# A change to a kernel

A Trainium2 kernel in Tile. Each change is traced through the code before it is run; then its result is given, and at the end why.

## The inputs

From the reference program:

~~~python
D_MODEL = 2048
BATCH = 1
SEQ = 512
DEPTH = 1
CHUNK = 64
LEFT_CHUNKS = 8
BAND = LEFT_CHUNKS + 1
MIX_WIDTH = D_MODEL
ATTN_WIDTH = MIX_WIDTH // 2
POOL_WIDTH = MIX_WIDTH - ATTN_WIDTH
HEAD_DIM = 128
N_HEADS = ATTN_WIDTH // HEAD_DIM
REL_CLIP = 128
POOL_WINDOWS = (2, 4, 8, 16)
N_POOL_GROUPS = len(POOL_WINDOWS)
POOL_GROUP = POOL_WIDTH // N_POOL_GROUPS
IN_WIDTH = 3 * ATTN_WIDTH + POOL_WIDTH
D_FF = 5632
CONV_WIDTH = 3
NORM_EPS = 1e-6
kernel_name = "hybrid_chunked_attn_multiscale_pool_convffn"
_drawn_inputs = setup_inputs
def setup_inputs(seed: int = 0) -> dict:
    key = jax.random.key(seed)
    ks = jax.random.split(key, 16)
    f32 = jnp.float32
    nrm = lambda k, shape, s: jax.random.normal(k, shape, f32) * s
    gain = lambda k, n: 1.0 + 0.02 * jax.random.normal(k, (DEPTH, n), f32)
    return {
        "x": nrm(ks[0], (BATCH, SEQ, D_MODEL), 1.0),
        "pre_mix_g": gain(ks[1], D_MODEL),
        "w_in": nrm(ks[2], (DEPTH, D_MODEL, IN_WIDTH), D_MODEL ** -0.5),
        "rel_bias": nrm(ks[3], (DEPTH, N_HEADS, 2 * REL_CLIP + 1), 0.1),
        "pool_w": nrm(ks[4], (DEPTH, N_POOL_GROUPS, POOL_GROUP, POOL_GROUP), POOL_GROUP ** -0.5),
        "pool_scale": gain(ks[5], POOL_WIDTH),
        "w_o": nrm(ks[6], (DEPTH, MIX_WIDTH, D_MODEL), MIX_WIDTH ** -0.5),
        "post_mix_g": gain(ks[7], D_MODEL),
        "pre_ffn_g": gain(ks[8], D_MODEL),
        "w_up": nrm(ks[9], (DEPTH, D_MODEL, 2 * D_FF), D_MODEL ** -0.5),
        "conv_w": nrm(ks[10], (DEPTH, CONV_WIDTH, 2 * D_FF), CONV_WIDTH ** -0.5),
        "conv_b": nrm(ks[11], (DEPTH, 2 * D_FF), 0.01),
        "w_down": nrm(ks[12], (DEPTH, D_FF, D_MODEL), D_FF ** -0.5),
        "post_ffn_g": gain(ks[13], D_MODEL),
    }
def setup_inputs(seed=0):
    import zlib
    import numpy as np
    out = dict(_drawn_inputs(seed))
    spreads = {}
    factors = {'pre_mix_g': 3.249,
     'rel_bias': 5.425,
     'pool_scale': 3.342,
     'post_mix_g': 3.428,
     'pre_ffn_g': 3.434,
     'conv_b': 6.831,
     'post_ffn_g': 4.813}
    for name, (base, spread) in spreads.items():
        noise = np.random.default_rng([zlib.crc32(name.encode()), seed]).standard_normal(out[name].shape)
        drawn = base * np.exp(spread * noise) if base else spread * noise
        out[name] = __import__('jax').numpy.asarray(drawn.astype(out[name].dtype))
    for name, factor in factors.items():
        out[name] = (out[name] * factor).astype(out[name].dtype)
    return out
~~~

## The kernel

This version passes the check below. Parts that the changes do not touch are left out, as marked.

~~~python
# ... lines 1 to 5 stand in the diff
from concourse._compat import with_exitstack
from concourse.masks import make_identity
F32 = mybir.dt.float32
F32R = mybir.dt.float32r
AF = mybir.ActivationFunctionType
ALU = mybir.AluOpType
AX = mybir.AxisListType
P = 128
S = 512
D = 2048
NT = S // P
KD = D // P
CHUNK = 64
HEADS = 8
DH = 128
ATTN = HEADS * DH
WINDOWS = (2, 4, 8, 16)
F = 5632
KF = F // P
EPS = 1e-6
WARM = 9
NU = KF // 2
PLAIN = 1
CU = 4
AHEAD = 3
SCALE = 1.0 / math.sqrt(DH)
PAD = 16
WIDE = S + 64
V_PREMIX = 0
V_PREFFN = V_PREMIX + KD
# ... lines 36 to 42 left out
class Weights:
    def __init__(self, specs, load, made, ahead, raws):
        self.specs, self.load, self.made, self.ahead, self.tiles, self.used = specs, load, made, ahead, [], 0
        self.limit, self.raws, self.loaded = len(specs), raws, []
    def prefetch(self, n=None):
        self.prefetch_to(self.used + (self.ahead if n is None else n))
    def prefetch_to(self, upto):
        upto = min(self.limit, upto)
        while len(self.tiles) < upto:
            while len(self.loaded) < min(self.limit, len(self.tiles) + 1 + self.raws):
                self.loaded.append(self.load(*self.specs[len(self.loaded)]))
            self.tiles.append(self.made(*self.loaded[len(self.tiles)]))
    def get(self, name, ahead=None):
        assert self.specs[self.used][0] == name, (self.specs[self.used][0], name)
        self.used += 1
        self.prefetch(0)
        self.prefetch(ahead)
        tile_, self.tiles[self.used - 1] = self.tiles[self.used - 1], None
        return tile_
@with_exitstack
def encoder_layer(ctx: ExitStack, tc: tile.TileContext, x, xT, vecs, rel, post_mix, post_ffn,
                  w_qk, w_v, w_u, pool_w, w_o, w_up, w_down, out):
    nc = tc.nc
    ctx.enter_context(tc.manual_schedule(engines={mybir.EngineType.PE}))
    const = ctx.enter_context(tc.tile_pool(name="const", bufs=1))
    phase = ctx.enter_context(ExitStack())
    big = phase.enter_context(tc.tile_pool(name="big", bufs=1))
    mixing = ctx.enter_context(ExitStack())
    psum = ctx.enter_context(tc.tile_pool(name="psum", bufs=8, space=bass.MemoryType.PSUM))
    dram = ctx.enter_context(tc.tile_pool(name="dram", bufs=1, space=bass.MemoryType.DRAM))
    def place(pool, n):
        pool.tile([P, n // 4], F32, tag="place", bufs=1, name="place")
    place(const, 96)
    def bank(name):
# ... lines 77 to 82 stand in the diff
        return big.tile([P, 1024], F32R, tag="w4", bufs=8, name=name)
    vec = const.tile([P, V_ALL], F32, name="vec")
    nc.sync.dma_start(vec[:, :V_CONV], vecs[:, :V_CONV])
    ident = const.tile([P, P], F32, name="ident")
    make_identity(nc, ident)
    ones = const.tile([P, 1], F32, name="ones")
    nc.vector.memset(ones, 1.0)
    early = const.tile([P, P], F32, name="early")
    nc.vector.memset(early, 0.0)
    table = const.tile([P, 1], F32, name="table")
    nc.scalar.activation(table, ones, AF.Copy)
    mhalf = const.tile([P, NT], F32, name="mhalf")
    nc.vector.memset(mhalf, -0.5)
    idle = bank("idle")
    for _ in range(WARM):
        nc.tensor.matmul(idle[:, :P], early, early, start=True, stop=True)
    def col(v, i):
        return vec[:, v + i:v + i + 1]
    def split(hi, lo, src, scale=None):
        if scale is None:
            rounded = nc.scalar.activation(hi, src, AF.Copy)
            rest = nc.vector.tensor_sub(lo, src, f32(hi))
        else:
            rounded = nc.scalar.activation(hi, src, AF.Copy, scale=scale)
            rest = nc.vector.scalar_tensor_tensor(lo, src, scale, f32(hi), op0=ALU.mult, op1=ALU.subtract)
        split.last, split.rest = rounded.ins, rest.ins
        return rounded.ins
    def load_w(name, src, a, b):
        n = a * b
        raw = raw4(name + "r")
        flat_ = len(src.shape) == 2
        load_w.last = nc.sync.dma_start(
            raw[:, :n] if flat_ else raw[:, :n].rearrange("p (a b) -> p a b", a=a), src).ins
        return name, raw, n, a
    def round_w(name, raw, n, a):
        hi, lo = w4(name + "h"), w4(name + "l")
        split(hi[:, :n], lo[:, :n], raw[:, :n])
        return tuple(v[:, :n].rearrange("p (a b) -> p a b", a=a) for v in (hi, lo))
    def mm3(ps, l, r, first, last, onto=False):
        nc.tensor.matmul(ps, l[0], r[0], start=first, stop=False, skip_group_check=onto)
        low = ps if len(r[1].shape) == 2 else ps.rearrange("p (a b) -> p a b", a=2)
        nc.tensor.matmul(low, l[0], r[1], start=False, stop=False, skip_group_check=onto)
        nc.tensor.matmul(ps, l[1], r[0], start=False, stop=last, skip_group_check=onto)
    def mm2(ps, w, pairs, fresh, turned):
        def wide(kb, last):
            nc.tensor.matmul(ps, w[0][:, kb], pairs[kb][0], start=fresh and not kb, stop=last,
                             skip_group_check=not fresh)
        def narrow(kb, last):
            pair, hi = pairs[kb]
            sl = slice(hi * pair.shape[-1] // 2, (hi + 1) * pair.shape[-1] // 2)
            nc.tensor.matmul(ps[:, sl], w[1][:, kb], pair[:, sl], start=False, stop=last,
                             skip_group_check=not fresh)
        n = len(pairs)
        for step, at in ((narrow, 0), (wide, 1)) if turned else ((wide, 0), (narrow, 1)):
# ... lines 137 to 139 left out
        return big.tile([P, 2, a, b], F32R, tag="hT", bufs=4, name=name)
# ... lines 141 to 163 left out
    def rstd(r, ssq):
        nc.vector.tensor_scalar(r, ssq, 1.0 / D, EPS, op0=ALU.mult, op1=ALU.add)
# ... lines 166 to 169 left out
    def qk_specs(h):
        return [[(f"{what}{h}_{i}", w_qk[h, n, i], 8, P) for i in range(2)] for n, what in enumerate("qk")]
# ... lines 172 to 183 left out
    def wo_specs(i, cc):
        whole = wo_sum[i][cc] if i in wo_sum else wo_block(cc, *{1: (0, 0), 2: (1, 0), 3: (1, 1)}[i])
        parts = [slice(2 * k, 2 * k + 2) for k in range(4)]
        return [(f"wo{i}_{cc}_{k}", whole[:, sl, :], 2, 512)
                for k, sl in enumerate(parts)]
# ... lines 189 to 214 left out
    def sums_in_dram():
        def pace():
            v = const.tile([P, 1], F32, tag="pace", bufs=4, name="pace")
            with tc.issue_after(split.rest):
                nc.vector.memset(v, 0.0)
            return nc.gpsimd.memset(v, 1.0).ins
        def copy(dest, source):
            if more_sums.paced:
                with tc.issue_after(pace()):
                    nc.gpsimd.dma_start(dest, source)
                return
            with tc.issue_after(load_w.last):
                nc.sync.dma_start(dest, source)
        def add(dest, source):
            with tc.issue_after(pace()) if more_sums.paced else nullcontext():
                nc.gpsimd.dma_start(dest, source, accum_op=ALU.add)
        def wo_step(step, i, at):
            for cc in range(2):
                source = wo_block(cc, *at) if type(at) is tuple else wo_sum[at][cc]
                for k in range(2):
                    sl = slice(4 * k, 4 * k + 4)
                    step(wo_sum[i][cc][:, sl, :], source[:, sl, :])
                    yield
        for step, i, at in ((copy, 5, (0, 0)), (add, 5, (0, 1)), (copy, 6, 5), (add, 6, (1, 1)),
                            (copy, 7, (1, 1)), (add, 7, (0, 1)), (copy, 4, 6), (add, 4, (1, 0))):
            yield from wo_step(step, i, at)
        for step, i, at in ((copy, 5, (0, 0)), (add, 5, (0, 1)), (copy, 7, (1, 1)), (copy, 6, 5),
                            (add, 7, (0, 1)), (add, 6, (1, 1)), (copy, 4, 6), (add, 4, (1, 0))):
            for cc in range(2):
                step(first_sum[i][cc], first_block(cc, *at) if type(at) is tuple else first_sum[at][cc])
                yield
# ... lines 246 to 253 left out
    T = S // 2
    hsum, early_x, mixing_w = (ctx.enter_context(ExitStack()) for _ in range(3))
    place(hsum.enter_context(tc.tile_pool(name="place_ph", bufs=1, side="right")), 224)
    ph = hsum.enter_context(tc.tile_pool(name="ph", bufs=1, side="right", reuse_waits="tile"))
    px = early_x.enter_context(tc.tile_pool(name="px", bufs=1, reuse_waits="tile"))
# ... lines 259 to 266 left out
    for kb in range(KD):
        i, o = divmod(kb, 8)
        nc.sync.dma_start(xt[kb // 4][:, kb % 4, :], xT[kb * P:(kb + 1) * P, :])
        for n, what in enumerate("qk"):
            if kb in chunks:
                raw, hi, lo = first[f"{what}0_{i}"]
                sl = slice(o * P, (o + chunks[kb]) * P)
                nc.sync.dma_start(raw[:, sl], w_qk[0, n, i][:, sl])
                split(hi[:, sl], lo[:, sl], raw[:, sl])
        last_split = split(*g_split(hT, kb), xt[kb // 4][:, kb % 4, :].rearrange("p (a b) -> p a b", a=2),
# ... lines 277 to 290 left out
    def v_steps(i, ps):
        for n, c in enumerate(VORDER[i]):
            w = weights.get(f"v{i}_{c}", 2 if (i, n) == (1, 0) else None)
            if not i:
                pairs.prefetch(3 - FIRST_PART + weights.used)
            for j in range(2):
# ... lines 297 to 299 left out
                if j and not i:
                    pairs.prefetch(3 - FIRST_PART + weights.used)
                yield
# ... lines 303 to 308 left out
    def scaled(q):
        for kb in range(4 * q, 4 * q + 4):
            v = xt[q][:, kb % 4, :]
            with tc.issue_after(last_split):
# ... lines 313 to 319 left out
            yield
    differences = []
    def x_sums():
        for i in range(2):
            yield from scaled(2 + i)
            yield from scaled(i)
            a11, a21, a12, a22 = (xt[2 * k + i][:, :, t * T:(t + 1) * T] for k in range(2) for t in range(2))
            def keep(n, v):
                split(*(ms[n][:, 4 * i:4 * i + 4, p, :] for p in range(2)), v)
            nc.vector.tensor_sub(a22, a22, a21)
            keep(5, a22)
            nc.vector.tensor_sub(a21, a11, a21)
            differences.append(a21)
            nc.vector.scalar_tensor_tensor(a11, a22, -1.0, a11, op0=ALU.mult, op1=ALU.subtract)
            keep(6, a11)
            nc.vector.scalar_tensor_tensor(a12, a11, -1.0, a12, op0=ALU.mult, op1=ALU.subtract)
            keep(3, a12)
            yield
    class Pairs:
        RAW, AHEAD = 8, 4
        def __init__(self):
# ... lines 341 to 343 left out
            order = [(k, i) for _, k, i in sorted((7 * k + at, k, i) for k in range(n) for i, at in place_of.items())]
            self.order = begin + [at for at in order if at not in begin]
            self.order.insert(-2, (None, None))
            self.raw, self.made, self.loaded, self.used = {}, [], 0, 0
        def load(self, k, i):
            def raw(what, tile_, m, kh):
                load_w.last = nc.sync.dma_start(tile_, w_qk[k + 1, m, kh]).ins
                self.raw[k, what] = tile_
            if i == 1:
                raw("x", raw4("wx") if not k else p0.tile([P, 1024], F32, tag="wx", bufs=3, name="wx"), 0, 0)
                raw("w", raw4("ww"), 1, 0)
            elif i == 2:
                raw("z", raw4("wz"), 0, 1)
            elif i == 5:
                raw("y", raw4("wy") if k else p0.tile([P, 1024], F32, tag="wx", bufs=3, name="wy"), 1, 1)
        def make(self, k, i):
            if k is None:
                weights.prefetch_to(FIRST_PART + 1)
                self.made.append(None)
                return
            x, w, y, z = (self.raw.get((k, what)) for what in "xwyz")
            hi, lo = w4("wfh"), w4("wfl")
            split(hi, lo, {3: y, 7: y, 2: z}.get(i, x))
# ... lines 367 to 374 left out
            self.made.append(tuple(v.rearrange("p (a b) -> p a b", a=8) for v in (hi, lo)))
        def prefetch(self, n):
            if n <= 0:
                return
            while self.loaded < min(len(self.order), self.used + n + self.RAW - self.AHEAD):
                self.load(*self.order[self.loaded])
                self.loaded += 1
            while len(self.made) < min(len(self.order), self.used + n):
                self.make(*self.order[len(self.made)])
            over = self.used + n - len(self.order)
            if over > 0:
                weights.prefetch_to(FIRST_PART + 1 + over)
        def get(self):
            while self.order[self.used][0] is None:
                self.used += 1
            self.used += 1
            self.prefetch(self.AHEAD)
            v, self.made[self.used - 1] = self.made[self.used - 1], None
            return v
# ... lines 394 to 396 left out
    for n, _ in enumerate(v_steps(0, psv)):
# ... lines 398 to 401 left out
        if n == 9:
            for i, v in enumerate(differences):
                split(*(hT[i][:, :, at, :] for at in AT[1]), v)
            early_x.close()
            p0 = mixing_w.enter_context(tc.tile_pool(name="p0", bufs=1, reuse_waits="tile"))
# ... lines 407 to 426 left out
    def qk_tile(tag, n, bufs=1):
# ... lines 428 to 430 left out
    def qk_product(k, i):
        w = pairs.get()
# ... lines 433 to 462 left out
    def restore():
        for i in range(2):
            v = p0.tile([P, 1024], F32, tag="wx", bufs=3, name=f"xr{i}").rearrange("p (a b) -> p a b", a=4)
            nc.sync.dma_start(v, xT[4 * i * P:4 * (i + 1) * P, T:].rearrange("(a p) n -> p a n", p=P))
            for a in range(4):
                split(*g_half(hT, 4 * i + a, 1), v[:, a, :], col(V_PREMIX, 4 * i + a))
    steps, state = None, {}
    for k, i in [at for at in pairs.order if at[0] is not None]:
# ... lines 471 to 477 left out
        if (k, i) == pairs.order[2]:
            spread1()
        if (k, i) == (pairs.n - 1, 7):
# ... lines 481 to 484 left out
            restore.last = nc.sync.dma_start(state["bias", 0], rel[0]).ins
# ... lines 486 to 489 left out
    acc = mixing.enter_context(tc.tile_pool(name="acc", bufs=1, reuse_waits="tile"))
# ... lines 491 to 493 left out
    with tc.tile_pool(name="p1", bufs=2, reuse_waits="tile") as p1:
# ... lines 495 to 497 left out
        for g, w in enumerate(WINDOWS):
# ... lines 499 to 501 left out
        for tag, bufs in (("u", 1), ("us", 2)):
# ... lines 503 to 513 left out
        def project(name, between=None):
            ps = bank(name)
            for i in range(2):
                if i and between:
                    between()
                w = weights.get(f"{name}_{i}")
# ... lines 520 to 523 left out
        def load_bias(h):
            state["bias", h] = t512("bias", bufs=2)
            with tc.issue_after(restore.last):
                nc.sync.dma_start(state["bias", h], rel[h])
        def load_z(h):
            state["z", h] = p1.tile([P, 2, S], F32, tag="zq", bufs=1, name="zq")
            with tc.issue_after(load_w.last if h == 1 else restore.last):
                nc.sync.dma_start(state["z", h], zqk[h])
        def ready_head(h):
            v = state.pop(("z", h))
            with tc.issue_after(split.rest):
                nc.vector.tensor_mul(v, v, RR)
            pair = [p1.tile([P, 2, S], F32R, tag="qk" + p, bufs=1, name="qk" + p) for p in "hl"]
            split(*pair, v)
# ... lines 538 to 544 left out
        def v_ready():
            vh, vl = state["v"]
            for t in range(NT):
                with tc.issue_after(split.last):
                    split(vh[:, t, :], vl[:, t, :], f32(vl)[:, t, :], rt[:, t:t + 1])
        def scores(h):
            (q, k), bias = state.pop(("qk", h)), state.pop(("bias", h))
            with tc.issue_after(split.rest):
# ... lines 553 to 559 left out
            for t in range(NT):
                n, ps = (t + 1) * P, products[t]
                s = t512("s", bufs=4)
                nc.vector.scalar_tensor_tensor(s[:, :n], ps[:, :n], SCALE, bias[:, S - n:],
                                               op0=ALU.mult, op1=ALU.add)
# ... lines 565 to 574 left out
        def turn(h):
# ... lines 576 to 582 left out
            for k in range(NT):
                n, at = S - k * P, PT_AT[k] + k * P - PT_Q[k]
                split(pth[:, at:at + n], ptl[:, at:at + n], pts[k])
# ... lines 586 to 592 left out
        def pool_keep(g, j, ps):
# ... lines 594 to 608 left out
            nc.vector.scalar_tensor_tensor(d[:, PAD:], cur[:, 2 * PAD:], 1.0 / w, u[:, 2 * PAD:],
                                           op0=ALU.mult, op1=ALU.subtract)
            hi, lo = t512(f"dh{j}", F32R, 1), t512(f"dl{j}", F32R, 1)
            split(hi, lo, d)
            state["pool", g, j] = hi, lo
        def pool_mix(g, keep_):
            w = weights.get(f"pm{g}")
# ... lines 616 to 687 left out
        def wo_left(name, k, t, tiles=None):
# ... lines 689 to 691 left out
            parts = tiles
            for i, v in enumerate(half(k, t)):
                split(*(w[:, 4 * i:4 * i + 4, :] for w in parts), v)
            return parts
        ready_tiles, step = {}, [0]
        def ready_step():
            n, step[0] = step[0], step[0] + 1
            for b, (at, j) in enumerate(ready_parts):
# ... lines 700 to 704 left out
                elif n == begin + 5:
                    v, hi = ready_tiles[b]
                    split(hi, v.bitcast(F32R), v)
# ... lines 708 to 713 left out
        def wo_product(i, cc, left, between=None):
            at = 2 * cc + (4 if i in (2, 5, 3) else 0)
            ps = wo_banks[at:at + 2]
            for q in range(4):
                w = weights.get(f"wo{i}_{cc}_{q}")
# ... lines 719 to 728 left out
        a11 = wo_left("a11", 0, 0)
        pool_keep(3, 1, u7)
        ps1 = [wo_product(1, cc, a11) for cc in range(2)]
        pool_mix(3, keep_mix)
        a12 = wo_left("a12", 1, 0)
    x2d = [dram.tile([P, D], F32, name=f"x2d{t}") for t in range(2, NT)]
    place(ctx.enter_context(tc.tile_pool(name="place", bufs=1, side="right")), 224)
    summed = ctx.enter_context(ExitStack())
    sums_pool = summed.enter_context(tc.tile_pool(name="ps", bufs=1, side="right", reuse_waits="tile"))
    p3 = mixing.enter_context(tc.tile_pool(name="p3", bufs=1, reuse_waits="tile"))
    def h8(n, name, dt=F32):
        return sums_pool.tile([P, 2048], dt, tag=f"h{n}", name=name)
    if True:
        y11, y12, y21, y22 = (h8(n, f"y{at}").rearrange("p (a b) -> p a b", a=2)
                              for n, at in enumerate((11, 12, 21, 22)))
# ... lines 744 to 771 left out
        for cc in range(2):
            add_out(y11, cc, wo_product(2, cc, a12))
        for v, w in zip(half(0, 0), half(0, 1)):
            nc.vector.scalar_tensor_tensor(v, v, -1.0, w, op0=ALU.mult, op1=ALU.subtract)
# ... lines 776 to 781 left out
        for v, w in zip(half(1, 0), half(0, 0)):
            nc.vector.scalar_tensor_tensor(v, v, -1.0, w, op0=ALU.mult, op1=ALU.subtract)
# ... lines 784 to 786 left out
        for v, w in zip(half(0, 0), half(1, 1)):
            nc.vector.scalar_tensor_tensor(v, v, -1.0, w, op0=ALU.mult, op1=ALU.subtract)
        s3 = wo_left("s3", 0, 0)
        a22 = wo_left("a22", 1, 1, [acc8(f"a22{p}", "A", F32R).rearrange("p (a b) -> p a b", a=8) for p in "hl"])
# ... lines 791 to 795 left out
        def norm(t0):
            r = rm[:, t0:t0 + 2, :]
            nc.vector.reduce_sum(r[:, :, 0], ssq[:, t0:t0 + 2, :], axis=AX.X)
            nc.vector.tensor_scalar(r[:, :, 0], r[:, :, 0], 1.0 / D, EPS, op0=ALU.mult, op1=ALU.add)
# ... lines 800 to 805 left out
        def x2(t0, y, l, cs):
            for t in range(2):
                v = xn[t0 + t][:, l * D // 2 + cs.start:l * D // 2 + cs.stop]
                nc.vector.scalar_tensor_tensor(v, y[:, t, cs], rm[:, t0 + t, l:l + 1], v, op0=ALU.mult, op1=ALU.add)
        def keep_x(t0, behind=None):
            for t in range(t0, t0 + 2):
                for l in range(2):
                    with tc.issue_after(behind) if behind else nullcontext():
                        square(xn[t][:, l * D // 2:(l + 1) * D // 2], ssq2[:, t, l:l + 1])
                nc.sync.dma_start(x2d[t - 2] if t >= 2 else out[t * P:(t + 1) * P, :], xn[t])
        def norm_x(t0):
            r = rn[:, t0:t0 + 2]
            nc.vector.reduce_sum(r, ssq2[:, t0:t0 + 2, :], axis=AX.X)
            nc.vector.tensor_scalar(r, r, 1.0 / D, EPS, op0=ALU.mult, op1=ALU.add)
            nc.gpsimd.tensor_tensor(r, r, mhalf[:, :2], op=ALU.pow)
        hn, wholes = {}, {}
        def quarter(k, t, i):
            return tuple(hT[2 * k + i][:, :, at, :] for at in AT[t])
        def turn_back(t0, pair, ps):
# ... lines 825 to 834 left out
            if pair % 2:
                i = pair // 2 % 2
                split(*quarter(pair // 4, t0 // 2, i), v[:, 4 * i:4 * i + 4, :])
# ... lines 838 to 850 left out
        for t in range(2):
            hn[t] = h8(t, f"hn{t}")
            for l in range(2):
                cs = slice(l * D // 2, (l + 1) * D // 2)
                nc.scalar.activation(hn[t][:, cs], xn[t][:, cs], AF.Copy, scale=rn[:, t:t + 1])
        wholes[0, 0] = whole_tile(h8(5, "a11"))
        for cc in range(2):
            add_out(y22, cc, wo_product(7, cc, s3))
        for t in range(2):
            square(y22[:, t, :], ssq[:, 2 + t, 0:1])
        scaled(y22, 1)
        wholes[1, 0] = whole_tile(acc8("a12", "B"))
        load_x(2, acc8("x2", "B"))
        def finish_last(cc, ps):
            g = gain[:, columns(cc)]
            for t in range(2):
                square(ps[t], ssq[:, 2 + t, 1 + cc:2 + cc])
                nc.vector.tensor_mul(y21[:, t, columns(cc)], ps[t], g)
        def first_half(q):
            for i in range(2):
                turn_back(0, (0, 1, 4, 5, 2, 3, 6, 7)[2 * q + i], wo_banks[4 + (2 * q + i) % 4])
        finish_last(0, wo_product(4, 0, a22, first_half))
        load_x(3, h8(0, "x3"))
        class Factors:
            RAW, AHEAD = 10, 4
            def __init__(self):
                n = 2 * NU - PLAIN
                self.alone, self.open = (1, 2, 3, n - 1), False
                place_of = {1: 0, 6: 8, 2: 2, 7: 10, 5: 4, 4: 12, 3: 6}
                begin = [(0, 1), (1, 1), (0, 2), (2, 1), (1, 2), (3, 1), (2, 2), (3, 2)]
# ... lines 881 to 891 stand in the diff
                def raw(what, tile_, m, kh):
                    nc.sync.dma_start(tile_, self.block(k, m, kh))
                    self.raw[k, what] = tile_
                if k == "w":
                    weights.loaded.append(weights.load(*specs[len(weights.loaded)]))
                    return
                if i == 1 and (k, "w") not in self.raw:
                    raw("w" if k in self.alone else "x", raw4("wx") if k < 4 else raw_x("wx"), 0, 0)
                elif i == 5 and k in self.alone[:3]:
                    raw("x", raw_x("wx"), 0, 0)
                    self.add(k, "x", 1, 0)
                elif i == 5 and k == self.alone[-1]:
                    raw("w", raw_x("wx"), 0, 0)
                    raw("x", raw_x("wx"), 1, 0)
                elif i == 3:
                    raw("y", raw4("wy"), 1, 1)
                elif i == 2:
                    raw("z", raw4("wz"), 0, 1)
            def add(self, k, what, m, kh):
                nc.gpsimd.dma_start(self.raw[k, what], self.block(k, m, kh), accum_op=ALU.add)
            def make(self, k, i):
                if k == "w":
                    weights.tiles.append(weights.made(*weights.loaded[len(weights.tiles)]))
                    self.made.append(None)
# ... lines 916 to 922 stand in the diff
                if (k, i) == (self.alone[-1], 5):
                    nc.vector.tensor_add(v, v, self.raw[k, "w"])
                hi, lo = w4("wfh"), w4("wfl")
                split(hi, lo, v)
                if i == 1 and k not in self.alone:
                    self.add(k, "x", 1, 0)
                elif i == 5:
                    self.add(k, "x", 1, 1)
                elif i == 6:
                    self.add(k, "x", 0, 1)
                elif i == 3:
                    self.add(k, "y", 1, 0)
                return tuple(v.rearrange("p (a b) -> p a b", a=8) for v in (hi, lo))
            def prefetch(self, n):
                ahead = self.used + n + self.RAW - self.AHEAD
                ahead = ahead if self.open else min(ahead, 12)
                while self.loaded < min(len(self.order), ahead) and n > 0:
                    self.load(*self.order[self.loaded])
                    self.loaded += 1
                while len(self.made) < min(len(self.order), self.used + n):
                    self.make(*self.order[len(self.made)])
            def get(self):
                self.used += 1
                self.prefetch(0)
                self.prefetch(self.AHEAD if self.open else min(self.AHEAD - 1, 9 - self.used))
                v, self.made[self.used - 1] = self.made[self.used - 1], None
                return v
        factors = Factors()
        ps4 = wo_product(4, 1, a22, lambda q: factors.prefetch(q + 1))
        finish_last(1, ps4)
# ... lines 953 to 972 left out
    def right_tile(tag, name, dt=F32R):
        n = turns[tag] = turns.get(tag, -1) + 1
# ... lines 975 to 980 left out
    def right(c, cc):
# ... lines 982 to 988 left out
        order = yield
        while True:
            i = order
            if (c, (cc, i)) in ready_first:
                hi, lo = right_tile("wh", "bh"), right_tile("wl", "bl")
                for v, source in zip((hi, lo), ready_w[cc, i]):
                    with tc.issue_after(first_right.part) if first_right.part else nullcontext():
                        first_right.part = nc.gpsimd.dma_start(v, source.bitcast(F32R)).ins
                order = yield hi, lo
# ... lines 998 to 1000 left out
            else:
                for jl in {1: (11, 12), 6: (22,), 2: (21,)}.get(i, ()):
# ... lines 1003 to 1013 left out
            split(hi, lo, v)
            order = yield hi, lo
    def first_right(cc, i, ring):
        v = ring(f"t{i}")
        source = first_sum[i][cc] if i in first_sum else first_block(cc, *{2: (1, 0), 3: (1, 1)}[i])
        with tc.issue_after(first_right.last) if first_right.last else nullcontext():
            first_right.last = nc.sync.dma_start(v, source).ins
        return v
    first_right.last = first_right.part = None
    ready_first = [(0, at) for at in READY]
    ORDER = 1, 5, 6, 3, 7, 2, 4
# ... lines 1025 to 1032 left out
        ps = chains[cc, CHAIN[i]]
# ... lines 1034 to 1038 left out
        ps = chains[cc, CHAIN[i]]
# ... lines 1040 to 1074 left out
    if True:
        def taps(z, b, c):
            v = [col(V_CONV, 4 * b + i) for i in range(4)]
            nc.scalar.activation(c, z, AF.Identity, scale=v[2], bias=v[3])
            nc.vector.scalar_tensor_tensor(c[:, 1:], z[:, :S - 1], v[1], c[:, 1:], op0=ALU.mult, op1=ALU.add)
            nc.vector.scalar_tensor_tensor(c[:, 2:], z[:, :S - 2], v[0], c[:, 2:], op0=ALU.mult, op1=ALU.add)
        held = {}
# ... lines 1082 to 1097 left out
        def product(u, g, z):
# ... lines 1099 to 1103 left out
                taps(z[:, j, :], KF + 2 * u + j, c)
                nc.vector.tensor_mul(g[:, j, :], g[:, j, :], c)
            if u < NC * CU:
                for i in range(2):
                    nc.gpsimd.dma_start(gd[u // CU][i][:, u % CU, :, :], g[:, :, i * H:(i + 1) * H])
            elif u < NU - 1:
                nc.gpsimd.dma_start(gd_last[u - NC * CU], g)
            else:
                product.last = g
        def plain_z(ps):
            z = new_z()
            for j, sign in enumerate((1.0, -1.0)):
                nc.scalar.activation(z[:, j, :], ps[j], AF.Copy, scale=sign)
            return z
        T = S // 2
        hs = {}
        def h_factor(i, kb):
            if i in hs:
                return hs[i][kb // 4][:, kb % 4].rearrange("p a b -> p (a b)"), 0
            k, t = {1: (0, 0), 7: (0, 1), 2: (1, 0), 4: (1, 1)}[i]
            return hT[2 * k + kb // 4][:, kb % 4, 2 * t:2 * t + 2].rearrange("p a b -> p (a b)"), 1 - t
        def raw_x(name):
            n = raw_x.n = raw_x.n + 1
            return holder(("x01", "x23")[n // 2 % 2])[n % 2]
        raw_x.n = -1
        def h_sums():
            def keep(n, i, at, v):
                hs.setdefault(n, {})[i] = h8(at, f"h{n}{i}", F32R).rearrange("p (a b c) -> p a b c", a=4, b=2)
                split(*(hs[n][i][:, :, p, :] for p in range(2)), v)
            halves = [[wholes[k, t][:, 4 * i:4 * i + 4, :] for k in range(2) for t in range(2)] for i in range(2)]
# ... lines 1134 to 1147 stand in the diff
            return p3.tile([P, n, 2, T], F32, tag=tag, bufs=bufs, name=tag)
        def wide(v):
            return v.rearrange("p a b c -> p (a b c)")
        def keep(k, i):
            if i == 1:
                banks[k, "d"] = bank(f"qd_{k}")
                keep.copied = nc.scalar.activation(banks[k, "d"], banks[k, "a"], AF.Copy).ins
            elif i == 2:
                v, d = first_parts[:, k % 4, :], banks.pop((k, "d"))
                zs[k, "1"] = v
                nc.scalar.activation(v, d[:, :T], AF.Copy)
                nc.vector.tensor_add(v, d[:, T:], v)
            elif i in (5, 3) and k < 4:
                return
            elif i == 5:
                zs[k, "5"] = raw_x("zb")[:, :S] if k == end else holder("m8")[1]
                nc.scalar.activation(zs[k, "5"], banks[k, "g"], AF.Copy)
            elif i == 6:
                m = raw_x("zm") if k == end else holder("m8")[2]
                zs[k, "m"] = m.rearrange("p (a b c) -> p a b c", a=2, b=2)
                v = wide(zs[k, "m"][:, :1])
                keep.copied = nc.scalar.activation(v, banks[k, "a"], AF.Copy).ins
                nc.vector.tensor_add(v, banks[k, "g"] if k < 4 else banks.pop((k, "g")), v)
                if k < 4:
                    nc.vector.tensor_add(v, banks.pop((k, "e")), v)
            elif i == 7:
                v = wide(zs[k, "m"][:, 1:])
                keep.copied = nc.scalar.activation(v, banks[k, "a"], AF.Copy).ins
                nc.vector.tensor_add(v, banks.pop((k, "g")) if k < 4 else zs.pop((k, "5")), v)
            elif i == 4:
                keep_all(k)
# ... lines 1179 to 1192 left out
        def seven(k, i):
            w = factors.get()
            at = "e" if i == 3 and k < 4 else BANK[i]
            fresh = i in (1, 5) or at == "e"
            if fresh:
                banks[k, at] = bank(f"q{at}_{k}")
            mm2(banks[k, at], w, [h_factor(i, kb) for kb in range(8)], fresh, i in TURNED)
        def first_left():
            v = raw4("a").rearrange("p (u n) -> p u n", u=CU)
            nc.sync.dma_start(v, gd[0][0][:, :, 0, :])
            hi, lo = (w4(f"a{p}").rearrange("p (u n) -> p u n", u=CU) for p in "hl")
            split(hi, lo, v)
            return hi, lo
        first_parts = p3.tile([P, 4, T], F32, tag="junk", name="first_parts")
        end = factors.alone[-1]
        def start(k, i):
            seven(k, i)
            keep(k, i)
        def turn(*which):
            for pair in which:
                turn_back(2, pair, bank(f"xt{pair}"))
        for k, i in factors.order[:7]:
            start(k, i)
        turn(0, 1)
        behind_h = [(split.last, split.rest)]
        start(3, 2)
        turn(2, 3)
        behind_h.append((split.last, split.rest))
        factors.open = True
        turn(4, 5)
        ups = [bank(f"up0_{j}") for j in range(2)]
        for q in range(4):
# ... lines 1225 to 1232 stand in the diff
                for j in range(2):
                    mm3(ups[j], part(w, j, slice(kb % 4 * P, (kb % 4 + 1) * P)), g_both(hT, kb),
                        kb == 0, kb == KD - 1)
            more_sums(1)
            if not q:
# ... lines 1238 to 1244 stand in the diff
            next(r)
        def next_first():
            cc, i = ORDER0[len(firsts)]
            r = rights[cc].send(i)
            firsts.append((firsts[0][0] if firsts else first_left(), r))
        for k, i in factors.order[8 + 4 * PLAIN:]:
# ... lines 1251 to 1258 stand in the diff
            if (k, i) in ((2, 7), (5, 1)):
                u, z = zs.pop("late")
                with tc.issue_after(keep.copied):
                    gates[u] = gate(u, z)
            if (k, i) == (end, 6):
                summed.close()
                pr = ctx.enter_context(tc.tile_pool(name="pr", bufs=2, side="right", reuse_waits="tile"))
            if (k, i) == (end, 6):
                next_first()
            elif (k, i) == (end - 1, 4):
                next_first()
        for cc, (l, r) in enumerate(firsts):
            multiply(cc, 1, l, r)
    mixing.close()
    phase.close()
    with tc.tile_pool(name="p4", bufs=2, reuse_waits="tile") as p4:
        def ring(tag, shape, n):
            return lambda name, dt=F32: p4.tile([P, *shape], dt, tag=tag, bufs=n, name=name)
        raw2 = later["raw2"] = ring("raw2", (CU, S), 2)
        half_g = ring("g", (CU, 2, H), 2)
        slot_h, slot_l = ring("ah", (CU, H), 8), ring("al", (CU, H), 8)
        scratch = ring("scratch", (CU, H), 1)
        product_part = later["part"] = ring("part", (2, S), 5)
        for tag, n in LATER.items():
            later[tag] = ring(tag, (CU, S), n)
        for r in (product_part, later["wh"], half_g, later["raw1"], raw2, later["wl"], scratch, slot_h, slot_l):
            r("place")
        half_g("place")
        for _ in range(3):
            slot_l("place")
        def left(c):
# ... lines 1290 to 1293 left out
            i = yield
            a11, a12 = load(0)
            v = {1: a11, 2: a12}
            while True:
                if 7 not in v and (c or i not in (1, 2)):
                    a21, a22 = load(1)
                    s = scratch("s")
                    v.update({5: s, 7: a21, 6: s, 3: s, 4: a22})
                if i == 5:
                    nc.vector.tensor_sub(s, a22, a21)
                if i == 6:
                    nc.vector.scalar_tensor_tensor(s, s, -1.0, a11, op0=ALU.mult, op1=ALU.subtract)
                if i == 3:
                    nc.vector.scalar_tensor_tensor(s, a12, -1.0, s, op0=ALU.mult, op1=ALU.subtract)
                if i == 7:
                    nc.vector.tensor_sub(a21, a11, a21)
                hi, lo = slot_h("ah", F32R), slot_l("al", F32R)
                split(hi, lo, v[i])
                i = yield hi, lo
        def factors():
            for c in range(NC):
                ls, made = left(c), {}
# ... lines 1316 to 1321 left out
                order = [(cc, i) for cc in range(2) for i in ORDER]
                for cc, i in order if c else ORDER0[2:]:
                    with ExitStack() as behind:
                        if c == 0 and ((cc, i) == (1, 2) or i in (5, 6)):
                            for ins in first_split:
                                behind.enter_context(tc.issue_after(ins))
                        r = rs[cc].send(i)
                    if i not in made:
                        made[i] = ls.send(i)
                        if (c, i) == (0, 2):
                            first_split = split.last, split.rest
                    yield c, cc, i, made[i], r
# ... lines 1334 to 1338 left out
        for f in factors():
            ready.append(f)
            if firsts:
                firsts.pop(0)
                with tc.issue_after(split.last):
                    keep_product(0, len(ready) - 1, 1)
            if len(ready) == 2 and product.last is not None:
                with tc.issue_after(first_right.part):
                    nc.gpsimd.dma_start(gd_last[1], product.last)
                product.last = None
            if len(ready) > AHEAD:
                next_product()
        def last_g(i):
# ... lines 1352 to 1354 left out
            split(hi, lo, v)
            return hi, lo
        def last_w(i, cb, both):
# ... lines 1358 to 1360 left out
            split(hi, lo, v)
# ... lines 1362 to 1367 left out
        for k, (cb, i) in enumerate((cb, i) for cb in range(1, 4) for i in range(2)):
# ... lines 1369 to 1376 left out
        y = [ring_(f"y{t}").rearrange("p a b -> p (a b)") if t < 2 else
             ring_(f"y{t}").rearrange("p a b c -> p (a b c)") for t, ring_ in enumerate((raw2, raw2, half_g, half_g))]
# ... lines 1379 to 1388 left out
        def piece(tag, bufs, n=S):
            return p4.tile([P, n], F32, tag=tag, bufs=bufs, name=tag)
        parts, scaled, ssqs, befores = [[] for _ in range(NT)], [[] for _ in range(NT)], {}, {}
        def last(t, cols):
# ... lines 1393 to 1395 left out
            if not parts[t]:
                ssqs[t] = piece("ssq", 3, 5)
            ssq, n = ssqs[t], len(parts[t])
# ... lines 1399 to 1403 left out
            if cols.start % C == 0 and t < 2:
                scaled[t].append(row((slot_h, slot_l)[t], f"vg{t}"))
# ... lines 1406 to 1409 left out
            last.mul = nc.vector.tensor_mul(vg, v, gains[cols.start // C][:, cols.start % C:cols.start % C + width]).ins
            parts[t].append((cols, vg))
            if cols.stop < D and blocks(t)[n + 1].stop == D:
                befores[t] = piece("s3", 3, 1)
                nc.vector.reduce_sum(befores[t], ssq[:, :n + 1], axis=AX.X)
                nc.vector.tensor_scalar(befores[t], befores[t], 1.0 / D, EPS, op0=ALU.mult, op1=ALU.add)
# ... lines 1416 to 1418 left out
            nc.vector.scalar_tensor_tensor(r, ssq[:, n:n + 1], 1.0 / D, befores[t], op0=ALU.mult, op1=ALU.add)
# ... lines 1420 to 1426 left out
            for cols, vg in sorted(parts[t], key=lambda p: p[0].start - p[0].stop):
                res = x2_last[t - 2][cols.start // 1024][:, cols.start % 1024:(cols.stop - 1) % 1024 + 1]
                nc.vector.scalar_tensor_tensor(res, vg, r, res, op0=ALU.mult, op1=ALU.add)
# ... lines 1430 to 1438 left out
        for t in range(2):
            for cols in blocks(t)[:2]:
                last(t, cols)
        for t in range(2):
            for cols in blocks(t)[2:]:
                last(t, cols)
# ... lines 1445 to 1448 left out
        for t in range(2, 4):
            for cols in blocks(t):
                last(t, cols)
def kernel(x, pre_mix_g, w_in, rel_bias, pool_w, pool_scale, w_o, post_mix_g,
           pre_ffn_g, w_up, conv_w, conv_b, w_down, post_ffn_g):
    import numpy as np
    import concourse.bacc as bacc
    from concourse.bass_utils import run_bass_kernel_spmd
# ... lines 1457 to 1462 left out
    conv = np.stack([conv_w[0, 0], conv_w[0, 1], conv_w[0, 2], conv_b[0]], axis=-1)
# ... lines 1464 to 1473 left out
    ins = {
# ... lines 1475 to 1480 left out
    for name, a in ins.items():
        a = np.ascontiguousarray(a)
        arrays[f"in_{name}"] = a
        aps.append(nc.dram_tensor(f"in_{name}", a.shape, mybir.dt.from_np(a.dtype), kind="ExternalInput").ap())
# ... lines 1485 to 1489 left out
~~~

## The check

Each version is built for the chip and then run in the instruction-level simulator with its race detector on. The run must end, and the outputs must be finite and agree with the reference within bounds. A version can fail by a data race, a semaphore race, a deadlock, NaN or inf, wrong values, a read of memory that it has not written, or a refusal by the build. The simulator fills memory that was never written with NaN and refuses most reads of bytes that still belong to an earlier tile. Tile gives a tile its slot at its first write; tiles of one tag take their slots in the order in which the code first writes them, while other ready work may be reordered; a deadlock over slots is found when the kernel is built.

## Change 1, to the kernel above

~~~diff
--- before.py
+++ after.py
@@ -1,5 +1,5 @@
 import math
-from contextlib import ExitStack, nullcontext
+from contextlib import ExitStack, contextmanager, nullcontext
 import concourse.bass as bass
 import concourse.tile as tile
 from concourse import mybir
@@ -77,6 +77,12 @@
         return psum.tile([P, 512], F32, tag="ps", name=name)
     def acc8(name, which, dt=F32):
         return acc.tile([P, 2048], dt, tag="acc" + which, bufs=2, name=name)
+    @contextmanager
+    def behind_all(instructions):
+        with ExitStack() as stack:
+            for ins in instructions:
+                stack.enter_context(tc.issue_after(ins))
+            yield
     def raw4(name):
         return big.tile([P, 1024], F32, tag="raw", bufs=5, name=name)
     def w4(name):
@@ -881,11 +887,11 @@
                 lone = {5: 0, 3: 2, 6: 4, 7: 6, 4: 8}
                 end = [(n - 1, 5), (n - 2, 6), (n - 1, 3), (n - 1, 1), (n - 2, 7), (n - 1, 6), (n - 2, 4),
                        (n - 1, 7), (n - 1, 2), (n - 1, 4)]
-                order = sorted([(1 if (k, i) == (1, 5) else 5 * k + at, k, i) for k in range(4) for i, at in lone.items()] +
+                order = sorted([({(1, 5): 1}.get((k, i), 5 * k + at), k, i) for k in range(4) for i, at in lone.items()] +
                                [(18.5 + 7 * (k - 4) + at, k, i) for k in range(4, n) for i, at in place_of.items()])
                 self.order = begin + [(k, i) for _, k, i in order if (k, i) not in begin + end] + end
                 self.order[8:8] = [("w", q) for q in range(4 * PLAIN)]
-                self.raw, self.made, self.loaded, self.used, self.early = {}, [], 0, 0, {}
+                self.raw, self.made, self.loaded, self.used, self.early, self.behind = {}, [], 0, 0, {}, {}
             def block(self, k, m, kh):
                 return w_up[(PLAIN + k) // 2, (PLAIN + k) % 2, m, kh]
             def load(self, k, i):
@@ -916,7 +922,8 @@
                 elif (k, i) in self.early:
                     self.made.append(self.early.pop((k, i)))
                 else:
-                    self.made.append(self.parts(k, i))
+                    with behind_all(self.behind.get((k, i), ())):
+                        self.made.append(self.parts(k, i))
             def parts(self, k, i):
                 what = {1: "w" if k in self.alone else "x", 3: "y", 7: "y", 2: "z"}.get(i, "x")
                 v = self.raw[k, what]
@@ -1134,14 +1141,16 @@
             for i, (a11, a21, a12, a22) in enumerate(halves):
                 nc.vector.tensor_sub(a22, a22, a21)
                 keep(5, i, (1, 0)[i], a22)
-                nc.vector.tensor_sub(a21, a11, a21)
-            for i, (a11, a21, a12, a22) in enumerate(halves):
                 nc.vector.scalar_tensor_tensor(a22, a22, -1.0, a11, op0=ALU.mult, op1=ALU.subtract)
                 nc.vector.scalar_tensor_tensor(a12, a22, -1.0, a12, op0=ALU.mult, op1=ALU.subtract)
                 keep(3, i, (3, 2)[i], a12)
-            for i, (a11, a21, a12, a22) in enumerate(halves):
-                keep(6, i, (4, 5)[i], a22)
-            return [v[1] for v in halves]
+            behind_h.append((split.last, split.rest))
+            factors.behind[0, 6] = behind_h[-1]
+            with behind_all(behind_h[-1]):
+                for i, (a11, a21, a12, a22) in enumerate(halves):
+                    keep(6, i, (4, 5)[i], a22)
+            behind_h.append((split.last, split.rest))
+            return halves
         banks, gates = {}, {}
         zs = {}
         def pair_tile(tag, n, bufs=1):
@@ -1225,8 +1234,8 @@
             factors.used += 1
             factors.prefetch(0)
             with ExitStack() as behind_split:
-                for ins in behind_h[q] if q < 2 else ():
-                    behind_split.enter_context(tc.issue_after(ins))
+                if q < 2:
+                    behind_split.enter_context(behind_all(behind_h[q]))
                 factors.prefetch((1, 2, 3, factors.AHEAD)[q])
             w = weights.get(f"w00_{q}", 0)
             for kb in range(4 * q, 4 * q + 4):
@@ -1238,7 +1247,7 @@
                 turn(6, 7)
             if q == 1:
                 factors.early[0, 3] = factors.parts(0, 3)
-                a21_11 = h_sums()
+                halves = h_sums()
         first_z = plain_z(ups)
         rights, firsts = [right(0, cc) for cc in range(2)], []
         for r in rights:
@@ -1251,8 +1260,10 @@
             seven(k, i)
             keep(k, i)
             if (k, i) == (1, 5):
-                for at in range(2):
-                    split(*quarter(0, 1, at), a21_11[at])
+                with behind_all(behind_h[-1]):
+                    for at, (a11, a21, a12, a22) in enumerate(halves):
+                        nc.vector.tensor_sub(a21, a11, a21)
+                        split(*quarter(0, 1, at), a21)
             if (k, i) == (0, 6):
                 with tc.issue_after(keep.copied):
                     gates[0] = gate(0, first_z)
~~~

### Trace

1. The diff, hunk by hunk.
   - Import: adds `contextmanager`.
   - Helper `behind_all`: enters `tc.issue_after(ins)` for each instruction of a tuple. It touches no memory.
   - `Factors.__init__`: rewrites the sort key for (1, 5) and adds the dict `self.behind`.
   - `make`: wraps `self.parts(k, i)` in `behind_all(self.behind.get((k, i), ()))`. For (0, 6) the tags are w4 and raw.
   - `h_sums`: drops the early `nc.vector.tensor_sub(a21, a11, a21)`, merges two loops, puts the two `keep(6, ...)` calls behind earlier splits, appends two pairs to `behind_h`, and returns `halves`. Tags are h0 to h5 and the tiles of `wholes`.
   - q loop: `behind_all(behind_h[q])` for q < 2. `halves` replaces `a21_11`.
   - Block (1, 5): the subtraction a11 - a21 and the split into hT now stand here, behind `behind_h[-1]`.

2. The sort key. For (1, 5) the old expression gives 1, and `{(1, 5): 1}.get((k, i), 5 * k + at)` gives 1 as well. For (0, 3) both give 2, and for (3, 4) both give 23. The order is unchanged: eight entries of `begin`, four ("w", q), then (0, 5) at key 0, (1, 5) at 1, (0, 3) at 2, (0, 6) at 4.

3. The helper and names. `behind_all(())` enters nothing and yields once. `ExitStack` is imported. `behind_h` and `factors` are closed over by `h_sums` and looked up when it is called, at q == 1, when both exist. Does the index `behind_h[q]` shift? Entry 0 is appended after `start(3, 2)` setup's `turn(0, 1)`, entry 1 after `turn(2, 3)`. At q = 0 and q = 1 both are read before `h_sums` appends entries 2 and 3, and q = 2 and 3 read none. The choice is unchanged.

4. The algebra of `h_sums`. Per i, the old code gave a22' = a22 - a21, then a22'' = -a22' - a11, then a12' = -a22'' - a12. The old a21' = a11 - a21 was read by neither of the later two. The new order computes the same a22', a22'' and a12', and `keep(5)` splits a22' before a22'' overwrites it, with Tile ordering that WAR. The values for factors 5, 3 and 6 stay right, and the delayed a21' would also be right if a11 and a21 still exist then.

5. Where do a11 and a21 live? `halves` is built with k outer and t inner, so a11 = `wholes[0, 0]`, a21 = `wholes[0, 1]`, a12 = `wholes[1, 0]`, a22 = `wholes[1, 1]`. The printed line `wholes[0, 0] = whole_tile(h8(5, "a11"))` places a11 in tag h5. `h8` passes no bufs and `sums_pool` has `bufs=1`, so h5 has one slot of 2048 fp32 per partition, 8 KiB. The body of `whole_tile` and the allocation of `wholes[0, 1]` are in left-out lines.

6. Which tiles does `keep` take? `keep(n, i, at, v)` allocates `h8(at, ...)`.
   - n = 5: i = 0 takes h1, i = 1 takes h0.
   - n = 3: i = 0 takes h3, i = 1 takes h2.
   - n = 6: i = 0 takes h4, i = 1 takes h5.
   So the second `keep(6, ...)` first writes a new tile in the one slot of h5, which holds a11. In the old code every read of a11 (in `h_sums`, `tensor_sub(a21, a11, a21)` and the `a22` update, for i = 0 and 1) stood before `keep(6, 1, ...)`, so the release of a11 preceded the request for the slot.

7. In the new code, is a11 still live at that request? The block at (1, 5) has `nc.vector.tensor_sub(a21, a11, a21)` for both halves, and `a11` there is a view of the same h5 tile. It is traced after `h_sums`: `h_sums` runs at q == 1 of the loop over w00, and the (1, 5) block in the later loop. A tile's release depends on all its accessors, so the h5 slot is freed only after these two subtractions. The first write of the factor-6 tile, `nc.scalar.activation(hi, src, AF.Copy)` in `split` for i = 1, therefore waits for them.

8. Could the scheduler rescue this by issuing the subtractions before that split, since Vector work is not under the manual schedule? Their data are ready early: a11 and a21 are not written in `h_sums`. The new wrapper decides. `h_sums` ends with `behind_h.append((split.last, split.rest))` after the loop of `keep(6, ...)`, so `behind_h[-1]` at (1, 5) is the pair of the i = 1 split: `split.last` on ScalarE, `split.rest` a Vector `tensor_sub(lo, src, f32(hi))` that writes the factor-6 tile in h5. `issue_after(split.rest)` gives each Vector instruction traced in the block an edge to it, the two a11 subtractions included.

9. The chain closes as a cycle. ACT `hi` of factor 6, i = 1, waits for slot h5. Slot h5 waits for the release of a11. The release waits for `tensor_sub(a21, a11, a21)` at (1, 5). That subtraction waits, by its issue_after edge, for `split.rest` of factor 6, i = 1. `split.rest` reads `f32(hi)` and writes the same h5 tile, so it waits for the ACT `hi`. No member can start first, whatever the priorities. Is there a rebinding of a11 between? `halves` is captured once in `h_sums`, and the (1, 5) loop unpacks those same views.

10. The hook on (0, 6). `factors.behind[0, 6] = behind_h[-1]` is set when the last entry is the `keep(3, 1, ...)` pair, so the weight split of (0, 6) follows that and not the factor-6 split. The first `keep(6, 0, ...)` in h4 is behind that pair too. These edges point backwards in program order and the h3 and h2 splits need no weight of (0, 6), so this hook adds no visible cycle.

11. The hT quarter write at (1, 5): `quarter(0, 1, at)` was written at the same program point before, with the same value a11 - a21. Tile orders it against the readers of w00. No new hazard is seen there.

12. Weighing. The sort key, the helper and the algebra hold. The h5 slot is requested by `keep(6, 1, 5, ...)` while a11 has a later read that is explicitly ordered behind the split needing the slot. This is a slot cycle certain on every schedule, found when the kernel is built, before any value or race could show. The forecast is a deadlock.

Verdict before the run: it deadlocks (chance of passing: 4 in 100).

### Result

The version deadlocked.

~~~text
DeadlockException: Deadlock detected!
Tile x23_5753 (needed by I-5754, InstDMACopy from kernel.py::899) is waiting for a slot of tag 'accB' of pool 'acc' (bufs=2); all of that tag's slots are held by a12_5003, x01_5497.
Tile wz_5915 (needed by I-5916, InstDMACopy from kernel.py::899) is waiting for a slot of tag 'raw' of pool 'big' (bufs=5); all of that tag's slots are held by wx_5150, wy_5500, wy_5547, wy_5681, wy_5811.
Tile h30_5593 (needed by I-5594, InstActivation from kernel.py::109) is waiting for a slot of tag 'h3' of pool 'ps' (bufs=1); all of that tag's slots are held by a22_5257.
Tile h31_5602 (needed by I-5603, InstActivation from kernel.py::109) is waiting for a slot of tag 'h2' of pool 'ps' (bufs=1); all of that tag's slots are held by a21_5256.
If the tiles on a line above must be live at the same time, raise bufs= for their tag or give some of them another tag.
  line 1497, in kernel: with tile.TileContext(nc) as tc:
~~~

## Trying a fix

Line three of the message has h30, factor 3's first half, waiting for h3, held by a22. Both `keep(6, ...)` calls read a22, yet `behind_all(behind_h[-1])` puts them behind `keep(3, 1, ...)`, whose h31 waits in line four for h2, held by a21. The (1, 5) block reads a21 behind `keep(6, 1, ...)`. Both waits close; step 10 missed these edges. Step 9's h5 cycle also exists but is not listed. The x23 and wz lines are likely consequences. A factor-6 split cannot use the slot of the a22 it reads, so with these six tags a factor-3 half must follow both. Remove the first wrapper and let the differences follow only `keep(6, 0, ...)` in h4. Then a11 leaves h5 before h61. The other ordering stays.

~~~diff
--- before.py
+++ after.py
@@ -1147,8 +1147,8 @@
             behind_h.append((split.last, split.rest))
             factors.behind[0, 6] = behind_h[-1]
-            with behind_all(behind_h[-1]):
-                for i, (a11, a21, a12, a22) in enumerate(halves):
-                    keep(6, i, (4, 5)[i], a22)
-            behind_h.append((split.last, split.rest))
+            for i, (a11, a21, a12, a22) in enumerate(halves):
+                keep(6, i, (4, 5)[i], a22)
+                if not i:
+                    behind_h.append((split.last, split.rest))
             return halves
         banks, gates = {}, {}
~~~

The order is now possible: h60 into h4, the two differences and their splits, h61 into h5, then h30 into h3 and h31 into h2. The weight split of (0, 6) may wait for h31, because `seven(0, 6)` follows `seven(0, 3)`, which needs h31 anyway. No tile or space is added. The risk is an unseen holder of h4 or another slot wait in left-out lines; the earlier placement makes both unlikely. Chance of passing: 82 in 100.

The patched version passed the check.

The run confirms that an order of first writes exists once factor 6 no longer follows `keep(3, 1, ...)` and the differences no longer follow `keep(6, 1, ...)`, and that no second fault shows; the patched version was not run on a chip. It cures the fault and leaves the hook on (0, 6). It gives up ordering factor 6 behind factor 3, and the differences now follow only the first factor-6 split. The forecast's remark on h4's holder rested on left-out lines. Neither half of the patch was tested alone. "Both waits close" goes too far. Only the wait of h31 for h2 closes on itself. The wait of h30 for h3 hangs on it, because the edges on `keep(6, ...)` lead to the splits of `keep(3, 1, ...)`, which write h31 and do not need h30. "Line three" and "line four" count only the lines that begin with "Tile".

## Why change 1 failed

A slot is freed only after all accessors of its tile, which is Tile's rule, and each of these tags has one slot. An `issue_after` edge that puts a use of the old holder behind the new tile's first write therefore leaves no possible order. Here the first write of h31 waits for a21 to leave h2, a21 waits for its reads at (1, 5), those follow the splits of `keep(6, 1, ...)`, and these follow the splits of `keep(3, 1, ...)`, which write h31. Before the change the late reads of a22 and a21 also stood after `keep(3, ...)` in the code, but no edge tied them to its splits, so they could be issued first.

On a chip. The build stops while the instructions are being ordered, so no program exists and nothing reaches a chip.

The trace in hindsight. Partly by another cycle: steps 6 to 9 chose h5, held by a11. The printed code supports it, but the message lists no h5 wait, since factor 6 was already blocked. Its edge from (1, 5) to factor 6 also belongs to the reported cycle.

Step 3 words one place wrongly: "Entry 0 is appended after `start(3, 2)` setup's `turn(0, 1)`". `behind_h = [(split.last, split.rest)]` follows `turn(0, 1)` and stands before `start(3, 2)`. The conclusion about the index holds.

Step 5 left the holder of a21 open, in left-out lines, and never asked for a22's tag; the message settles h2 and h3.

Step 10 names the edge that puts `keep(6, ...)` behind the `keep(3, 1, ...)` pair and lets it pass with the (0, 6) hook. The hook is harmless, and the patched version passes with it, but the edge is a link of the reported cycle.

The patched version lacks the h5 cycle too: both subtractions that read a11 follow only the split of `keep(6, 0, ...)`, so they need not wait for the tile that takes h5.

To carry over. When a change adds `issue_after` edges among instructions that reuse the slots of a tag, check for each new tile whether any use of the tile whose slot it must take is ordered behind the new tile's first write, through those edges together with data dependencies and other slot waits.
